# A change to a kernel

A Trainium2 kernel in Tile. Each change is traced through the code before it is run; then its result is given, and at the end why.

## The inputs

From the reference program:

~~~python
D_MODEL = 1024
BATCH = 1
SEQ = 1024
DEPTH = 1
N_META = 16
BLOCK = 128
META_PAD = BLOCK - N_META
RET_HEADS = 4
RET_DK = D_MODEL // 8
RET_DV = D_MODEL // 4
DIFF_HEADS = 8
DIFF_HD = D_MODEL // 16
DIFF_VD = 2 * DIFF_HD
CONV_WIDTH = D_MODEL
CONV_K = 3
N_BRANCH = 3
BRANCH_W = D_MODEL
D_FF = 4 * D_MODEL
EPS = 1e-6
NEG_INF = -1e30
IN_WIDTHS = (RET_HEADS * RET_DK, RET_HEADS * RET_DK, RET_HEADS * RET_DV, RET_HEADS * RET_DV,
             2 * DIFF_HEADS * DIFF_HD, 2 * DIFF_HEADS * DIFF_HD, DIFF_HEADS * DIFF_VD,
             CONV_WIDTH, CONV_WIDTH, CONV_WIDTH, N_BRANCH * D_MODEL)
D_IN = sum(IN_WIDTHS)
kernel_name = "hybrid_retention_diffattn_shortconv_block"
_drawn_inputs = setup_inputs
def setup_inputs(seed: int = 0) -> dict:
    key = jax.random.key(seed)
    ks = jax.random.split(key, 13)
    nrm = jax.random.normal
    f32 = jnp.float32
    return {
        "x": nrm(ks[0], (BATCH, SEQ, D_MODEL), f32),
        "meta_tokens": nrm(ks[1], (N_META, D_MODEL), f32),
        "norm1_w": 1.0 + 0.02 * nrm(ks[2], (DEPTH, D_MODEL), f32),
        "w_in": nrm(ks[3], (DEPTH, D_MODEL, D_IN), f32) * D_MODEL ** -0.5,
        "conv_w": nrm(ks[4], (DEPTH, CONV_K, CONV_WIDTH), f32) * CONV_K ** -0.5,
        "diff_lambda": 0.1 * nrm(ks[5], (DEPTH, 4, DIFF_HD), f32),
        "diff_subln_w": 1.0 + 0.02 * nrm(ks[6], (DEPTH, DIFF_VD), f32),
        "w_branch": nrm(ks[7], (DEPTH, N_BRANCH, BRANCH_W, D_MODEL), f32) * BRANCH_W ** -0.5,
        "w_out": nrm(ks[8], (DEPTH, D_MODEL, D_MODEL), f32) * D_MODEL ** -0.5,
        "norm2_w": 1.0 + 0.02 * nrm(ks[9], (DEPTH, D_MODEL), f32),
        "w_up": nrm(ks[10], (DEPTH, D_MODEL, D_FF), f32) * D_MODEL ** -0.5,
        "w_down": nrm(ks[11], (DEPTH, D_FF, D_MODEL), f32) * D_FF ** -0.5,
        "final_norm_w": 1.0 + 0.02 * nrm(ks[12], (D_MODEL,), f32),
    }
def setup_inputs(seed=0):
    import zlib
    import numpy as np
    out = dict(_drawn_inputs(seed))
    spreads = {}
    factors = {'diff_subln_w': 7.148, 'norm2_w': 3.545, 'final_norm_w': 2.875}
    for name, (base, spread) in spreads.items():
        noise = np.random.default_rng([zlib.crc32(name.encode()), seed]).standard_normal(out[name].shape)
        drawn = base * np.exp(spread * noise) if base else spread * noise
        out[name] = __import__('jax').numpy.asarray(drawn.astype(out[name].dtype))
    for name, factor in factors.items():
        out[name] = (out[name] * factor).astype(out[name].dtype)
    return out
~~~

## The kernel

This version passes the check below. Parts that the changes do not touch are left out, as marked.

~~~python
import math
from contextlib import ExitStack
import numpy as np
import concourse.bacc as bacc
import concourse.bass as bass
import concourse.tile as tile
from concourse import mybir
from concourse._compat import with_exitstack
from concourse.bass_utils import run_bass_kernel_spmd
F32 = mybir.dt.float32
F32R = mybir.dt.float32r
I32 = mybir.dt.int32
AF = mybir.ActivationFunctionType
ALU = mybir.AluOpType
P = 128
D = 1024
SEQ = 1024
META = 16
T = SEQ + META
KT = D // P
FF = 4 * D
EPS = 1e-6
NEG = -1e30
LAM_INIT = 0.8 - 0.6 * math.exp(-0.3 * 0)
RH = 4
DH = 8
G_RQ, G_RK, G_RV, G_RG = 0, 4, 8, 16
G_DQ, G_DK, G_DV = 24, 32, 40
G_CB, G_CC, G_CX, G_GATE = 48, 56, 64, 72
CH_ALL = ((0, 348), (348, 346), (694, 346))
CH_TOK = ((META, 512), (META + 512, 512))
CH_CONV = ((META - 2, 342), (META + 340, 342), (META + 682, 342))
V_N1, V_N2, V_FN, V_CONV, V_SUB = 0, 8, 16, 24, 48
# ... lines 34 to 39 stand in the diff
    for i in range(k):
        w = -(-(n - c) // (k - i))
        w += w % 2
        w = min(w, n - c)
        out.append((c, w))
        c += w
    return out
@with_exitstack
def trunk_kernel(ctx: ExitStack, tc, x, w_in, w_branch, w_out, w_up, w_down, vecs, lam_in, consts, y):
    nc = tc.nc
    PSUM = bass.MemoryType.PSUM
    cp = ctx.enter_context(tc.tile_pool(name="cp", bufs=1))
    wp = ctx.enter_context(tc.tile_pool(name="wp", bufs=3))
    sp = ctx.enter_context(tc.tile_pool(name="sp", bufs=1))
    sm = ctx.enter_context(tc.tile_pool(name="sm", bufs=6))
    ps = ctx.enter_context(tc.tile_pool(name="ps", bufs=1, space=PSUM))
    dp = ctx.enter_context(tc.tile_pool(name="dp", bufs=1, space=bass.MemoryType.DRAM))
    SLOTS = {"H": 16, "A": 6, "Q": 4, "B": 4, "S": 2, "C": 8, "t2": 7, "R": 1}
    PSB = {"mm": 3, "s": 2, "t": 2, "o": 1}
    uid = [0]
    def slot(tag, shape, dt=F32):
        uid[0] += 1
        return sp.tile(shape, dt, tag=tag, bufs=SLOTS[tag], name=f"{tag}{uid[0]}")
    def bank(tag):
        uid[0] += 1
        return ps.tile([P, 512], F32, tag=tag, bufs=PSB[tag], name=f"p{tag}{uid[0]}")
    def small(shape, tag, dt=F32, bufs=4):
        uid[0] += 1
        return sm.tile(shape, dt, tag=tag, bufs=bufs, name=f"{tag}{uid[0]}")
    def dram(shape):
        uid[0] += 1
        return dp.tile(shape, F32, tag=f"d{uid[0]}", name=f"d{uid[0]}")
    v = nc.vector
    a = nc.scalar
    def f32(ap):
# ... lines 75 to 87 stand in the diff
    def rt(col, h, n=P):
# ... lines 89 to 97 stand in the diff
        a.copy(out=hi, in_=src)
        (eng or v).tensor_tensor(out=lo, in0=src, in1=f32(hi), op=ALU.subtract)
    HW = D // 2
    def weights(src, tag=None):
        out = []
        with tc.high_priority():
            for z in range(2):
                uid[0] += 1
                raw = wp.tile([P, HW], F32, tag="raw", name=f"raw{uid[0]}")
                nc.sync.dma_start(out=raw, in_=src[:, z * HW:(z + 1) * HW])
                if tag is None:
                    hi = wp.tile([P, HW], F32R, tag="whi", name=f"whi{uid[0]}")
                    lo = wp.tile([P, HW], F32R, tag="wlo", name=f"wlo{uid[0]}")
                else:
                    both = slot(tag, [P, 2, HW], F32R)
                    hi, lo = both[:, 0], both[:, 1]
                split(raw, hi, lo, nc.gpsimd)
                out.append((hi, lo))
        return out
    def kstep(pt, wt, xs, i, c0, w, start, stop):
        hi, lo = wt[i // 4]
        s = slice((i % 4) * P, (i % 4 + 1) * P)
        xh, xl = xs[i]
        nc.tensor.matmul(pt, lhsT=hi[:, s], rhs=xh[:, c0:c0 + w], start=start, stop=False)
        nc.tensor.matmul(pt, lhsT=hi[:, s], rhs=xl[:, c0:c0 + w], start=False, stop=False)
        nc.tensor.matmul(pt, lhsT=lo[:, s], rhs=xh[:, c0:c0 + w], start=False, stop=stop)
    def gemm(wt, xs, c0, w, tag="mm"):
        pt = bank(tag)[:, 0:w]
        n = len(xs)
        for i in range(n):
            kstep(pt, wt, xs, i, c0, w, i == 0, i == n - 1)
        return pt
    def gemm2(wt, xs):
        pts = [bank("mm") for _ in range(2)]
        n = len(xs)
        for i in range(n):
            for j in range(2):
                kstep(pts[j], wt, xs, i, j * 512, 512, i == 0, i == n - 1)
        return pts
    def rstd_from(ssq, n, r, u):
        a.activation(out=r, in_=ssq, func=AF.Ln, scale=1.0 / n, bias=epst)
        a.activation(out=r, in_=r, func=AF.Exp, scale=-0.5)
        v.scalar_tensor_tensor(out=u, in0=ssq, scalar=n * EPS, in1=r, op0=ALU.add, op1=ALU.mult)
        v.scalar_tensor_tensor(out=u, in0=u, scalar=-0.5 / n, in1=r, op0=ALU.mult, op1=ALU.mult)
        v.scalar_tensor_tensor(out=r, in0=u, scalar=1.5, in1=r, op0=ALU.add, op1=ALU.mult)
        return r
    def split_scaled(src, scale, hi, lo):
        a.activation(out=hi, in_=src, func=AF.Copy, scale=scale)
        v.scalar_tensor_tensor(out=lo, in0=src, scalar=scale, in1=f32(hi), op0=ALU.mult, op1=ALU.subtract)
    xr = [slot("C", [P, T]) for _ in range(KT)]
# ... lines 148 to 151 left out
    H = [(slot("H", [P, T], F32R), slot("H", [P, T], F32R)) for _ in range(KT)]
    R = slot("R", [P, T])
    def first_groups(g0, g1):
# ... lines 155 to 157 left out
        wts = [weights(w_in[g0])]
        load_x(range(1, 3))
        wts.append(weights(w_in[g1]))
        load_x(range(3, KT))
        pts = [[bank("mm") for _ in range(3)], [bank("s"), bank("s"), bank("t")]]
        def step(j, i):
            for (c0, w), pt in zip(CH_ALL, pts[j]):
                kstep(pt[:, 0:w], wts[j], H, i, c0, w, i == 0, i == KT - 1)
        for k in range(KT):
            split_scaled(xr[k], vec[:, V_N1 + k:V_N1 + k + 1], H[k][0], H[k][1])
# ... lines 168 to 170 left out
            a.activation(out=xr[k], in_=xr[k], func=AF.Square)
            if 0 < k < KT - 1:
                v.tensor_tensor(out=xr[0], in0=xr[0], in1=xr[k], op=ALU.add)
        for (c0, w), tag in zip(CH_ALL, ("o", "t", "o")):
            c = slice(c0, c0 + w)
            ssq = bank(tag)[:, 0:w]
            v.tensor_tensor(out=xr[0][:, c], in0=xr[0][:, c], in1=xr[KT - 1][:, c], op=ALU.add)
            nc.tensor.matmul(ssq, lhsT=ones, rhs=xr[0][:, c], start=True, stop=True)
            rstd_from(ssq, D, R[:, c], slot("t2", [P, w]))
        for k in (KT - 2, KT - 1):
            step(1, k)
        return [[pt[:, 0:w] for (c0, w), pt in zip(CH_ALL, pp)] for pp in pts]
    def scaled(out, pt, c0, w):
        v.tensor_tensor(out=out, in0=pt, in1=R[:, c0:c0 + w], op=ALU.mult)
    def lambdas():
        lamt = slot("t2", [P, 320])
        nc.sync.dma_start(out=lamt[:, 0:256], in_=lam_in)
        lp = lamt[:, 256:320]
        ls = small([P, 4], "ls", bufs=1)
        for i in range(2):
            v.tensor_tensor(out=lp, in0=lamt[:, i * 128:i * 128 + 64], in1=lamt[:, i * 128 + 64:i * 128 + 128], op=ALU.mult)
            v.tensor_reduce(out=ls[:, i:i + 1], in_=lp, axis=mybir.AxisListType.X, op=ALU.add)
        a.activation(out=ls[:, 2:4], in_=ls[:, 0:2], func=AF.Exp)
        v.tensor_tensor(out=nlam, in0=ls[:, 3:4], in1=ls[:, 2:3], op=ALU.subtract)
        v.tensor_scalar(out=nlam, in0=nlam, scalar1=-LAM_INIT, scalar2=None, op0=ALU.add)
        v.tensor_scalar(out=wsub, in0=vec[:, V_SUB:V_SUB + 1], scalar1=1.0 - LAM_INIT, scalar2=None, op0=ALU.mult)
    dT = [dram([P, SEQ]) for _ in range(KT)]
    cT = [dram([P, SEQ]) for _ in range(KT)]
    rT = [dram([P, SEQ]) for _ in range(KT)]
    def meta_stack(dst, src, first, scale=None):
        n = src.shape[-1]
        order = (0, 32, 64)
        hi_rows = (0, 64) if first else (0, 32)
        lo_row = 32 if first else 64
        for r0 in hi_rows:
            if scale is None:
                a.copy(out=dst[r0:r0 + META, 0:n], in_=src)
            else:
                a.activation(out=dst[r0:r0 + META, 0:n], in_=src, func=AF.Copy, scale=scale)
        if scale is None:
            v.tensor_tensor(out=dst[lo_row:lo_row + META, 0:n], in0=src, in1=f32(dst[0:META, 0:n]), op=ALU.subtract)
# ... lines 212 to 218 stand in the diff
            nc.sync.dma_start(out=cst, in_=consts)
            lambdas()
        else:
            wt = weights(w_in[G_DK + h])
            kp = (gemm(wt, H, c0, w) for c0, w in CH_ALL)
        kh0 = slot("A", [P, T], F32R)
        kh1 = slot("A", [P, T], F32R)
        kl = slot("A", [P, T], F32R)
        for (c0, w), pt in zip(CH_ALL, kp):
            c = slice(c0, c0 + w)
            kt = slot("t2", [P, w])
            scaled(kt, pt, c0, w)
            a.copy(out=kh0[0:64, c], in_=kt[0:64])
# ... lines 232 to 242 stand in the diff
            qt = slot("t2", [P, w])
            v.scalar_tensor_tensor(out=qt, in0=pt, scalar=qs, in1=R[:, c0:c0 + w], op0=ALU.mult, op1=ALU.mult)
            a.copy(out=q0[0:64, c], in_=qt[0:64])
# ... lines 246 to 338 stand in the diff
        wt = weights(w_in[G_CC + f])
# ... lines 340 to 414 stand in the diff
            for c0, w in CH_TOK:
                pt = gemm(wt, H, c0, w)
                yc = yt[z][:, c0 - META:c0 - META + w]
                gt = slot("t2", [P, w])
                sg = slot("t2", [P, w])
                scaled(gt, pt, c0, w)
# ... lines 421 to 442 stand in the diff
                c = half * 4 + i
                nc.tensor.matmul(sps[:, i * P:(i + 1) * P], lhsT=k32[:, META + c * P:META + (c + 1) * P],
                                 rhs=q32[:, c * P:(c + 1) * P], start=True, stop=True)
            ptf = slot("t2", [P, 4, P])
# ... lines 447 to 506 stand in the diff
    for br, src in ((2, cT), (1, dT), (0, rT)):
        def gate(f):
            if f >= KT:
                return None
            wt = weights(w_in[G_GATE + br * KT + f])
            out = []
            for c0, w in CH_TOK:
                pt = gemm(wt, H, c0, w)
                gt = slot("t2", [P, 512])
                scaled(gt, pt, c0, w)
                sig = a.activation(out=gt, in_=gt, func=AF.Sigmoid)
                last_sig[0] = sig
                out.append(gt)
            return out
        O = []
        def operands(ks):
            for k in ks:
                oh = slot(otags[2 * k], [P, SEQ], F32R)
                ol = slot(otags[2 * k + 1], [P, SEQ], F32R)
                for j in range(2):
                    uid[0] += 1
                    c = slice(j * 512, (j + 1) * 512)
                    raw = wp.tile([P, HW], F32, tag="raw", name=f"or{uid[0]}")
                    nc.sync.dma_start(out=raw, in_=src[k][:, c])
                    split(raw, oh[:, c], ol[:, c])
                O.append((oh, ol))
        gq = [gate(0)]
        operands(range(0, 4))
        gq.append(gate(1))
        operands(range(4, 8))
        for f in range(KT):
            gts = gq[f]
            wt = weights(w_branch[br * KT + f])
            if M[f] is None:
                M[f] = slot("C", [P, SEQ])
            if f == KT - 1:
                pts = gemm2(wt, O)
            else:
                pts = [gemm(wt, O, i * 512, 512) for i in range(2)]
            for i, pt in enumerate(pts):
                mc = M[f][:, i * 512:(i + 1) * 512]
                if br == 2:
                    v.tensor_tensor(out=mc, in0=pt, in1=gts[i], op=ALU.mult)
                else:
                    v.tensor_tensor(out=gts[i], in0=pt, in1=gts[i], op=ALU.mult)
                    v.tensor_tensor(out=mc, in0=mc, in1=gts[i], op=ALU.add)
            gq.append(gate(f + 2))
# ... lines 554 to 556 left out
    for k in range(KT):
        mh = slot("H", [P, SEQ], F32R)
        ml = slot("H", [P, SEQ], F32R)
        split(M[k], mh, ml)
        MO.append((mh, ml))
    X2, H2 = [], []
    acc = [None, None]
    for f in range(KT):
        wt = weights(w_out[f])
        x2 = slot("C", [P, SEQ])
        h2 = (slot(otags[2 * f], [P, SEQ], F32R), slot(otags[2 * f + 1], [P, SEQ], F32R))
        for i in range(2):
            uid[0] += 1
            c = slice(i * 512, (i + 1) * 512)
            raw = wp.tile([P, HW], F32, tag="raw", name=f"xr{uid[0]}")
            nc.sync.dma_start(out=raw, in_=x[:, f, META + i * 512:META + i * 512 + 512])
            pt = gemm(wt, MO, i * 512, 512)
            v.tensor_tensor(out=x2[:, c], in0=pt, in1=raw, op=ALU.add)
# ... lines 575 to 577 left out
    def sum_squares(c0, w):
        acc = slot("t2", [P, w])
        for k in range(KT):
# ... lines 581 to 583 left out
            else:
                sq = slot("t2", [P, w])
                a.activation(out=sq, in_=xc, func=AF.Square)
                v.tensor_tensor(out=acc, in0=acc, in1=sq, op=ALU.add)
        ssq = bank("o")[:, 0:w]
        nc.tensor.matmul(ssq, lhsT=ones, rhs=acc, start=True, stop=True)
        return ssq
    R2 = slot("R", [P, SEQ])
    for i in range(2):
        ssq = sum_squares(i * 512, 512)
        rstd_from(ssq, D, R2[:, i * 512:(i + 1) * 512], slot("t2", [P, 512]))
    NG = FF // (4 * P)
    def mlp_up(g):
        us = []
        for j in range(4):
            wt = weights(w_up[4 * g + j])
# ... lines 600 to 611 left out
        pt = gemm([wt], us, c0, w)
        xc = X2[f][:, c0:c0 + w]
        v.tensor_tensor(out=xc, in0=pt, in1=xc, op=ALU.add)
    def last_down(wts, us, c0, w):
        acc, tail = None, []
        for f in range(KT):
            down_acc(wts[f // 2][f % 2], us, f, c0, w)
            xc = X2[f][:, c0:c0 + w]
            sq = slot("t2", [P, w])
# ... lines 621 to 629 left out
    def finish(c0, w, parts):
        ssq = bank("o")[:, 0:w]
# ... lines 632 to 635 left out
        for j in range(KT // n):
            ot = slot("B", [P, n, w])
            for k in range(n):
                eng = nc.gpsimd if (n * j + k) % 4 == 3 else v
                eng.tensor_tensor(out=ot[:, k], in0=X2[n * j + k][:, c0:c0 + w], in1=r, op=ALU.mult)
            nc.sync.dma_start(out=y[:, n * j:n * j + n, c0:c0 + w], in_=ot)
    us = mlp_up(0)
    for g in range(NG):
        nus = mlp_up(g + 1) if g + 1 < NG else None
        if g + 1 < NG:
            for fp in range(4):
                wt = weights(w_down[4 * g + fp])
                for z in range(2):
                    for i in range(2):
                        down_acc(wt[z], us, 2 * fp + z, i * 512, 512)
        else:
            wts = [weights(w_down[4 * g + fp], tag="H") for fp in range(4)]
            todo = []
            for c0, w in ((0, 512), (512, 256), (768, 256)):
                todo.append((c0, w, last_down(wts, us, c0, w)))
                if len(todo) > 1:
                    finish(*todo.pop(0))
            finish(*todo.pop(0))
        us = nus
def shape_consts():
    i = np.arange(P, dtype=np.float64)[:, None]
    j = np.arange(T, dtype=np.float64)[None, :]
    dist = META + 7 * P + i - j
    z = np.where(dist >= 0, -dist, NEG)
    ident = np.eye(P)
# ... lines 666 to 669 left out
    for h in range(RH):
        lg = math.log1p(-2.0 ** (-5.0 - h))
        cols[:, R_GK + h] = np.exp(-lg * (r + 1)) * sc
        cols[:, R_KD + h] = np.exp(lg * (P - 1 - r)) * sc
        cols[:META, R_KM + h] = np.exp(lg * (META - 1 - r[:META])) * sc
        cols[:, R_S + h] = np.exp(lg * (r + 1))
        cols[:, R_S2 + h] = np.exp(2 * lg * (r + 1))
    return np.concatenate([z, ident, mask, cols], axis=1).astype(np.float32)
# ... lines 678 to 680 left out
def kernel(x, meta_tokens, norm1_w, w_in, conv_w, diff_lambda, diff_subln_w, w_branch, w_out,
           norm2_w, w_up, w_down, final_norm_w):
    g = [np.asarray(t) for t in (x, meta_tokens, norm1_w, w_in, conv_w, diff_lambda, diff_subln_w, w_branch,
                                 w_out, norm2_w, w_up, w_down, final_norm_w)]
    x, meta_tokens, norm1_w, w_in, conv_w, diff_lambda, diff_subln_w, w_branch, w_out, norm2_w, w_up, w_down, final_norm_w = g
    xt = np.concatenate([meta_tokens, x[0]], axis=0).T
    col = lambda t: t.reshape(KT, P).T
# ... lines 688 to 691 left out
    arrays = {
        "xt": xt.reshape(KT, P, T).transpose(1, 0, 2),
        "w_in": tile_cols(w_in[0]),
        "w_branch": np.concatenate([tile_cols(w_branch[0, i]) for i in range(3)], axis=0),
        "w_out": tile_cols(w_out[0]),
        "w_up": tile_cols(w_up[0]),
        "w_down": wd,
        "vecs": vecs,
        "lam": np.broadcast_to(diff_lambda[0].reshape(1, 256), (P, 256)),
        "consts": shape_consts(),
    }
    arrays = {k: np.ascontiguousarray(t) for k, t in arrays.items()}
# ... lines 704 to 710 stand in the diff
    return np.ascontiguousarray(yt.transpose(1, 0, 2).reshape(D, SEQ).T).reshape(1, SEQ, D)
~~~

## The check

Each version is built for the chip and then run in the instruction-level simulator with its race detector on. The run must end, and the outputs must be finite and agree with the reference within bounds. A version can fail by a data race, a semaphore race, a deadlock, NaN or inf, wrong values, a read of memory that it has not written, or a refusal by the build. The simulator fills memory that was never written with NaN and refuses most reads of bytes that still belong to an earlier tile. Tile gives a tile its slot at its first write; tiles of one tag take their slots in the order in which the code first writes them, while other ready work may be reordered; a deadlock over slots is found when the kernel is built.

## Change 1, to the kernel above

~~~diff
--- before.py
+++ after.py
@@ -34,6 +34,8 @@
 R_GK, R_KD, R_KM, R_S, R_S2 = 0, 4, 8, 12, 16
 C_Z, C_ID, C_MASK, C_RT = 0, T, T + P, T + 2 * P
 C_W = T + 2 * P + 20
+ATT_WAITS = (0, 1, 1, 1, 1, 2, 2, 2, 1, 1, 2, 2)
+RET_WAITS = (2, 1, 2, 1, 2, 1, 2, 1, 2)
 def split_cols(n):
     k = max(1, -(-n // 512))
     out, c = [], 0
@@ -75,13 +77,12 @@
         return ap.bitcast(F32)
     cst = cp.tile([P, C_W], F32, name="cst")
     vec = cp.tile([P, 49], F32, name="vec")
-    ones = cp.tile([P, P], F32, name="ones")
-    zero = cp.tile([P, P], F32, name="zero")
+    onesr = cp.tile([P, P], F32R, name="onesr")
     epst = cp.tile([P, 1], F32, name="epst")
     wsub = cp.tile([P, 1], F32, name="wsub")
     nlam = cp.tile([P, 1], F32, name="nlam")
     ma = [cp.tile([96, 256], F32R, name=f"ma{i}") for i in range(1)]
-    vm = [cp.tile([96, P], F32R, name=f"vm{i}") for i in range(1)]
+    vm = [cp.tile([96, P], F32R, name=f"vm{i}") for i in range(2)]
     ident = cst[:, C_ID:C_ID + P]
     mask = cst[:, C_MASK:C_MASK + P]
     zb = cst[:, C_Z:C_Z + T]
@@ -89,9 +90,9 @@
         return cst[0:n, C_RT + col + h:C_RT + col + h + 1]
     with tc.high_priority():
         a.preload_act_table_set("natural_log_exp_and_others")
+    v.memset(epst, EPS)
+    ones = f32(onesr)
     v.memset(ones, 1.0)
-    v.memset(epst, EPS)
-    v.memset(zero, 0.0)
     for t in ma + vm:
         v.memset(f32(t), 0.0)
     def split(src, hi, lo, eng=None):
@@ -212,7 +213,14 @@
         else:
             v.scalar_tensor_tensor(out=dst[lo_row:lo_row + META, 0:n], in0=src, scalar=scale,
                                    in1=f32(dst[0:META, 0:n]), op0=ALU.mult, op1=ALU.subtract)
-    def diff_dense(h):
+    def transpose_pairs(src, ncol, each):
+        for half in range(2):
+            tp = bank("t")
+            for i in range(4):
+                c0 = META + (half * 4 + i) * P
+                nc.tensor.transpose(tp[:, i * P:(i + 1) * P], src[:, c0:c0 + P], ident)
+            each(half, tp)
+    def diff_dense(h, out):
         qs = 0.125 * 2.0 ** (h + 1)
         if h == 0:
             kp, vp = first_groups(G_DK, G_DV)
@@ -232,11 +240,22 @@
             a.copy(out=kh1[64:128, c], in_=kt[64:128])
             v.tensor_tensor(out=kl[0:64, c], in0=kt[0:64], in1=f32(kh0[0:64, c]), op=ALU.subtract)
             v.tensor_tensor(out=kl[64:128, c], in0=kt[64:128], in1=f32(kh1[64:128, c]), op=ALU.subtract)
-        nc.sync.dma_start(out=f32(kh0[64:128, :]), in_=f32(kh0[0:64, :]))
-        nc.sync.dma_start(out=f32(kh1[0:64, :]), in_=f32(kh1[64:128, :]))
+            if c0 + w == T:
+                nc.sync.dma_start(out=f32(kh0[64:128, :]), in_=f32(kh0[0:64, :]))
+                nc.sync.dma_start(out=f32(kh1[0:64, :]), in_=f32(kh1[64:128, :]))
+            yield
+        if h > 0:
+            wt = weights(w_in[G_DV + h])
+            vp = (gemm(wt, H, c0, w) for c0, w in CH_ALL)
+        vf = slot("B", [P, T])
+        for (c0, w), pt in zip(CH_ALL, vp):
+            scaled(vf[:, c0:c0 + w], pt, c0, w)
+            yield
         wt = weights(w_in[G_DQ + h])
         q0 = slot("Q", [P, SEQ], F32R)
         q1 = slot("Q", [P, SEQ], F32R)
+        vh = slot("C", [P, SEQ], F32R)
+        vl = slot("C", [P, SEQ], F32R)
         for c0, w in CH_TOK:
             pt = gemm(wt, H, c0, w)
             c = slice(c0 - META, c0 - META + w)
@@ -246,93 +265,102 @@
             a.copy(out=q1[64:128, c], in_=qt[64:128])
             v.tensor_tensor(out=q0[64:128, c], in0=qt[0:64], in1=f32(q0[0:64, c]), op=ALU.subtract)
             v.tensor_tensor(out=q1[0:64, c], in0=qt[64:128], in1=f32(q1[64:128, c]), op=ALU.subtract)
-        if h > 0:
-            wt = weights(w_in[G_DV + h])
-            vp = (gemm(wt, H, c0, w) for c0, w in CH_ALL)
-        vf = slot("B", [P, T])
-        for (c0, w), pt in zip(CH_ALL, vp):
-            scaled(vf[:, c0:c0 + w], pt, c0, w)
-        vh = slot("C", [P, SEQ], F32R)
-        vl = slot("C", [P, SEQ], F32R)
-        tp = bank("t")
-        nc.tensor.transpose(tp[0:META, 0:P], vf[:, 0:META], ident)
-        meta_stack(vm[0], tp[0:META, 0:P], False)
-        for half in range(2):
-            tp = bank("t")
-            for i in range(4):
-                c0 = META + (half * 4 + i) * P
-                nc.tensor.transpose(tp[:, i * P:(i + 1) * P], vf[:, c0:c0 + P], ident)
-            split(tp, vh[:, half * 512:half * 512 + 512], vl[:, half * 512:half * 512 + 512])
-        return (q0, q1), (kh0, kh1), kl, vh, vl
+            if c0 == META:
+                tp = bank("t")
+                nc.tensor.transpose(tp[0:META, 0:P], vf[:, 0:META], ident)
+                meta_stack(vm[h % 2], tp[0:META, 0:P], False)
+                transpose_pairs(vf, P, lambda i, tp: split(tp, vh[:, i * 512:i * 512 + 512], vl[:, i * 512:i * 512 + 512]))
+            yield
+        out.append(((q0, q1), (kh0, kh1), kl, vh, vl))
     def diff_attn(h, ops):
         q, kh, kl, vh, vl = ops
         slope = 2.0 ** -(h + 1)
         o32 = slot("C", [P, SEQ])
-        for g in range(4):
-            att = []
-            for b in (2 * g + 1, 2 * g + 2):
-                n = META + P * b
-                qc = slice((b - 1) * P, b * P)
-                off = (8 - b) * P
-                st = small([P, 2], "st")
-                pr = []
-                for m in range(2):
-                    pt = slot("B" if m == 0 else "S", [P, n])
-                    pr.append(pt)
-                    rows = slice(64 * m, 64 * m + 64)
-                    mx = None
-                    for c0, w in split_cols(n):
-                        sps = bank("s")
-                        cw = max(w, 256)
-                        c = slice(c0, c0 + cw)
-                        nc.tensor.matmul(sps[:, 0:cw], lhsT=q[m][:, qc], rhs=kh[m][:, c], start=True, stop=False)
-                        nc.tensor.matmul(sps[:, 0:cw], lhsT=q[m][rows, qc], rhs=kl[rows, c], start=False, stop=True)
-                        mn = small([P, 1], "mx", bufs=8)
-                        v.tensor_tensor_reduce(out=pt[:, c0:c0 + w], in0=sps[:, 0:w], in1=zb[:, off + c0:off + c0 + w],
-                                               scale=1.0, scalar=(-3.0e38 if mx is None else mx),
-                                               op0=ALU.add, op1=ALU.max, accum_out=mn)
-                        mx = mn
-                    nb = small([P, 1], "nb")
-                    v.tensor_scalar(out=nb, in0=mx, scalar1=-slope, scalar2=None, op0=ALU.mult)
-                    a.activation(out=pt, in_=pt, func=AF.Exp, scale=slope, bias=nb, accum_out=st[:, m:m + 1])
-                rs = small([P, 2], "rs")
-                v.reciprocal(out=rs, in_=st)
-                v.tensor_scalar(out=pr[1], in0=pr[1], scalar1=rs[:, 1:2], scalar2=nlam, op0=ALU.mult, op1=ALU.mult)
-                v.scalar_tensor_tensor(out=pr[0], in0=pr[0], scalar=rs[:, 0:1], in1=pr[1], op0=ALU.mult, op1=ALU.add)
-                att.append(pr[0])
+        def logits(b, m, st):
+            n = META + P * b
+            qc = slice((b - 1) * P, b * P)
+            off = (8 - b) * P
+            pt = slot("B" if m == 0 else "S", [P, n])
+            rows = slice(64 * m, 64 * m + 64)
+            mx = None
+            for c0, w in split_cols(n):
+                sps = bank("s")
+                cw = max(w, 256)
+                c = slice(c0, c0 + cw)
+                nc.tensor.matmul(sps[:, 0:cw], lhsT=q[m][:, qc], rhs=kh[m][:, c], start=True, stop=False)
+                nc.tensor.matmul(sps[:, 0:cw], lhsT=q[m][rows, qc], rhs=kl[rows, c], start=False, stop=True)
+                mn = small([P, 1], "mx", bufs=8)
+                v.tensor_tensor_reduce(out=pt[:, c0:c0 + w], in0=sps[:, 0:w], in1=zb[:, off + c0:off + c0 + w],
+                                       scale=1.0, scalar=(-3.0e38 if mx is None else mx),
+                                       op0=ALU.add, op1=ALU.max, accum_out=mn)
+                mx = mn
+            nb = small([P, 1], "nb")
+            v.tensor_scalar(out=nb, in0=mx, scalar1=-slope, scalar2=None, op0=ALU.mult)
+            a.activation(out=pt, in_=pt, func=AF.Exp, scale=slope, bias=nb, accum_out=st[:, m:m + 1])
+            return pt
+        def combine(p0, p1, st):
+            rs = small([P, 2], "rs")
+            v.reciprocal(out=rs, in_=st)
+            v.tensor_scalar(out=p1, in0=p1, scalar1=rs[:, 1:2], scalar2=nlam, op0=ALU.mult, op1=ALU.mult)
+            v.scalar_tensor_tensor(out=p0, in0=p0, scalar=rs[:, 0:1], in1=p1, op0=ALU.mult, op1=ALU.add)
+        def values(g, att):
             op = bank("o")[:, 0:256]
             tp = bank("t")
             for i in range(2):
                 nc.tensor.transpose(tp[0:META, i * P:(i + 1) * P], att[i][:, 0:META], ident)
             meta_stack(ma[0], tp[0:META, 0:256], True)
-            nc.tensor.matmul(op, lhsT=vm[0], rhs=ma[0], start=True, stop=False)
+            nc.tensor.matmul(op, lhsT=vm[h % 2], rhs=ma[0], start=True, stop=False)
             for p in range(g + 1):
                 tp = bank("t")
-                for tt in range(2):
-                    t = 2 * p + tt
-                    for i in range(2):
-                        masked = p == g and tt == 1 and i == 0
-                        src = zero if masked else att[i][:, META + t * P:META + (t + 1) * P]
-                        nc.tensor.transpose(tp[:, tt * 256 + i * P:tt * 256 + (i + 1) * P], src, ident)
                 ah = slot("t2", [P, 512], F32R)
                 al = slot("t2", [P, 512], F32R)
-                split(tp, ah, al)
+                z = P if p == g else 0
+                if z:
+                    nc.gpsimd.memset(f32(ah[:, 0:P]), 0.0)
+                    nc.gpsimd.memset(f32(al[:, 0:P]), 0.0)
+                for tt in range(2):
+                    for i in range(2):
+                        if z and tt == 1 and i == 0:
+                            continue
+                        c0 = META + (2 * p + tt) * P
+                        d0 = (1 - tt) * 256 + i * P
+                        nc.tensor.transpose(tp[:, d0:d0 + P], att[i][:, c0:c0 + P], ident)
+                split(tp[:, z:512], ah[:, z:512], al[:, z:512])
                 for tt in range(2):
                     t = slice((2 * p + tt) * P, (2 * p + tt + 1) * P)
-                    c = slice(tt * 256, tt * 256 + 256)
+                    c = slice((1 - tt) * 256, (1 - tt) * 256 + 256)
                     last = p == g and tt == 1
                     nc.tensor.matmul(op, lhsT=vh[:, t], rhs=ah[:, c], start=False, stop=False)
                     nc.tensor.matmul(op, lhsT=vh[:, t], rhs=al[:, c], start=False, stop=False)
                     nc.tensor.matmul(op, lhsT=vl[:, t], rhs=ah[:, c], start=False, stop=last)
             a.copy(out=o32[:, g * 256:(g + 1) * 256], in_=op)
-            if g % 2 == 1:
-                c = slice((g - 1) * 256, (g + 1) * 256)
-                sq = slot("t2", [P, 512])
-                a.activation(out=sq, in_=o32[:, c], func=AF.Square)
-                ssq = bank("t")
-                nc.tensor.matmul(ssq, lhsT=ones, rhs=sq, start=True, stop=True)
-                r = rstd_from(ssq, P, slot("t2", [P, 512]), sq)
-                v.scalar_tensor_tensor(out=o32[:, c], in0=o32[:, c], scalar=wsub, in1=r, op0=ALU.mult, op1=ALU.mult)
+        def subnorm(g):
+            oc = o32[:, g * 256:(g + 1) * 256]
+            wk = slot("t2", [P, 2, 256])
+            sq = slot("t2", [P, 2, 256], F32R)
+            a.activation(out=wk[:, 0], in_=oc, func=AF.Square)
+            split(wk[:, 0], sq[:, 0], sq[:, 1])
+            ssq = bank("t")[:, 0:256]
+            nc.tensor.matmul(ssq, lhsT=onesr, rhs=sq[:, 0], start=True, stop=False)
+            nc.tensor.matmul(ssq, lhsT=onesr, rhs=sq[:, 1], start=False, stop=True)
+            r = rstd_from(ssq, P, wk[:, 0], wk[:, 1])
+            v.scalar_tensor_tensor(out=oc, in0=oc, scalar=wsub, in1=r, op0=ALU.mult, op1=ALU.mult)
+        waits = ATT_WAITS
+        att = []
+        for b in range(1, 9):
+            st = small([P, 2], "st")
+            p0 = logits(b, 0, st)
+            p1 = logits(b, 1, st)
+            combine(p0, p1, st)
+            att.append(p0)
+            yield waits[b - 1]
+            if b % 2 == 0:
+                g = b // 2 - 1
+                values(g, att[-2:])
+                if g > 0:
+                    subnorm(g - 1)
+                yield waits[8 + g]
+        subnorm(3)
         nc.gpsimd.dma_start(out=dT[h], in_=o32)
     def conv(f):
         u = slot("C", [P, SEQ + 2])
@@ -340,75 +368,71 @@
         for c0, w in CH_CONV:
             pt = gemm(wt, H, c0, w)
             scaled(u[:, c0 - 14:c0 - 14 + w], pt, c0, w)
+            yield
         wt = weights(w_in[G_CX + f])
         for c0, w in CH_CONV:
             pt = gemm(wt, H, c0, w)
             uc = u[:, c0 - 14:c0 - 14 + w]
             v.tensor_tensor(out=uc, in0=pt, in1=uc, op=ALU.mult)
             nc.gpsimd.tensor_tensor(out=uc, in0=uc, in1=R[:, c0:c0 + w], op=ALU.mult)
+            yield
+        yield from conv_out(f, u)
+    def conv_out(f, u):
+        wt = weights(w_in[G_CB + f])
         yt = slot("C", [P, SEQ])
         cw = [vec[:, V_CONV + 3 * f + i:V_CONV + 3 * f + i + 1] for i in range(3)]
-        v.tensor_scalar(out=yt, in0=u[:, 0:SEQ], scalar1=cw[0], scalar2=None, op0=ALU.mult)
-        v.scalar_tensor_tensor(out=yt, in0=u[:, 1:SEQ + 1], scalar=cw[1], in1=yt, op0=ALU.mult, op1=ALU.add)
-        v.scalar_tensor_tensor(out=yt, in0=u[:, 2:SEQ + 2], scalar=cw[2], in1=yt, op0=ALU.mult, op1=ALU.add)
-        wt = weights(w_in[G_CB + f])
         for c0, w in CH_TOK:
             pt = gemm(wt, H, c0, w)
-            yc = yt[:, c0 - META:c0 - META + w]
+            t0 = c0 - META
+            yc = yt[:, t0:t0 + w]
+            v.tensor_scalar(out=yc, in0=u[:, t0:t0 + w], scalar1=cw[0], scalar2=None, op0=ALU.mult)
+            v.scalar_tensor_tensor(out=yc, in0=u[:, t0 + 1:t0 + 1 + w], scalar=cw[1], in1=yc, op0=ALU.mult, op1=ALU.add)
+            v.scalar_tensor_tensor(out=yc, in0=u[:, t0 + 2:t0 + 2 + w], scalar=cw[2], in1=yc, op0=ALU.mult, op1=ALU.add)
             v.tensor_tensor(out=yc, in0=pt, in1=yc, op=ALU.mult)
             nc.gpsimd.tensor_tensor(out=yc, in0=yc, in1=R[:, c0:c0 + w], op=ALU.mult)
-        nc.gpsimd.dma_start(out=cT[f], in_=yt)
-    for h in range(DH):
-        ops = diff_dense(h)
-        diff_attn(h, ops)
-        conv(h)
-    def ret_dense(h):
+            if c0 != META:
+                nc.gpsimd.dma_start(out=cT[f], in_=yt)
+            yield
+    def ret_dense(h, out):
         wt = weights(w_in[G_RK + h])
         k32 = slot("A", [P, T])
         for c0, w in CH_ALL:
             pt = gemm(wt, H, c0, w)
             scaled(k32[:, c0:c0 + w], pt, c0, w)
-        kth = slot("Q", [P, SEQ], F32R)
-        ktl = slot("Q", [P, SEQ], F32R)
-        tp = bank("t")
-        nc.tensor.transpose(tp[0:META, 0:P], k32[:, 0:META], ident)
-        meta_stack(vm[0], tp[0:META, 0:P], False, scale=rt(R_KM, h, META))
-        for half in range(2):
-            tp = bank("t")
-            for i in range(4):
-                c0 = META + (half * 4 + i) * P
-                nc.tensor.transpose(tp[:, i * P:(i + 1) * P], k32[:, c0:c0 + P], ident)
-            c = slice(half * 512, half * 512 + 512)
-            a.activation(out=kth[:, c], in_=tp, func=AF.Copy, scale=rt(R_KD, h))
-            v.scalar_tensor_tensor(out=ktl[:, c], in0=tp, scalar=rt(R_KD, h), in1=f32(kth[:, c]),
-                                   op0=ALU.mult, op1=ALU.subtract)
+            yield
         wt = weights(w_in[G_RQ + h])
         q32 = slot("A", [P, SEQ])
-        qh = slot("Q", [P, SEQ], F32R)
-        ql = slot("Q", [P, SEQ], F32R)
         for c0, w in CH_TOK:
             pt = gemm(wt, H, c0, w)
-            c = slice(c0 - META, c0 - META + w)
-            scaled(q32[:, c], pt, c0, w)
-            split(q32[:, c], qh[:, c], ql[:, c])
+            scaled(q32[:, c0 - META:c0 - META + w], pt, c0, w)
+            yield
         vt = [[slot("C", [P, 4, 256], F32R) for _ in range(2)] for _ in range(2)]
+        def turn(z, vf):
+            tp = bank("t")
+            nc.tensor.transpose(tp[0:META, 0:P], vf[:, 0:META], ident)
+            mv = tp[0:META, 0:P]
+            if h == 0 and z == 0:
+                mv = slot("t2", [META, P])
+                a.copy(out=mv, in_=tp[0:META, 0:P])
+                late.append(lambda: meta_stack(ma[0][:, 0:P], mv, True))
+            else:
+                meta_stack(ma[0][:, z * P:(z + 1) * P], mv, True)
+            def put_v(i, tp):
+                split(tp.rearrange("p (c v) -> p c v", v=P), vt[i][0][:, :, z * P:(z + 1) * P], vt[i][1][:, :, z * P:(z + 1) * P])
+            transpose_pairs(vf, P, put_v)
+        prev = None
         for z in range(2):
             wt = weights(w_in[G_RV + 2 * h + z])
             vf = slot("B", [P, T])
             for c0, w in CH_ALL:
                 pt = gemm(wt, H, c0, w)
                 scaled(vf[:, c0:c0 + w], pt, c0, w)
-            tp = bank("t")
-            nc.tensor.transpose(tp[0:META, 0:P], vf[:, 0:META], ident)
-            meta_stack(ma[0][:, z * P:(z + 1) * P], tp[0:META, 0:P], True)
-            for half in range(2):
-                tp = bank("t")
-                for i in range(4):
-                    c0 = META + (half * 4 + i) * P
-                    nc.tensor.transpose(tp[:, i * P:(i + 1) * P], vf[:, c0:c0 + P], ident)
-                tpv = tp.rearrange("p (c v) -> p c v", v=P)
-                split(tpv, vt[half][0][:, :, z * P:(z + 1) * P], vt[half][1][:, :, z * P:(z + 1) * P])
-        return q32, qh, ql, k32, kth, ktl, vt
+                if prev is not None and c0 == 0:
+                    turn(0, prev)
+                yield
+            prev = vf
+        out.append((q32, k32, vt))
+        late.append(lambda: turn(1, prev))
     def ret_gate(h, yt):
         for z in range(2):
             wt = weights(w_in[G_RG + 2 * h + z])
@@ -421,22 +445,31 @@
                 a.activation(out=sg, in_=gt, func=AF.Sigmoid)
                 v.tensor_tensor(out=yc, in0=yc, in1=gt, op=ALU.mult)
                 v.tensor_tensor(out=yc, in0=yc, in1=sg, op=ALU.mult)
-            nc.gpsimd.dma_start(out=rT[2 * h + z], in_=yt[z])
+                if c0 != META:
+                    nc.gpsimd.dma_start(out=rT[2 * h + z], in_=yt[z])
+                yield
     def mm3(out, l, r, start, stop):
         nc.tensor.matmul(out, lhsT=l[0], rhs=r[0], start=start, stop=False)
         nc.tensor.matmul(out, lhsT=l[0], rhs=r[1], start=False, stop=False)
         nc.tensor.matmul(out, lhsT=l[1], rhs=r[0], start=False, stop=stop)
-    def ret_core(h, ops):
-        q32, qh, ql, k32, kth, ktl, vt = ops
-        gam = 1.0 - 2.0 ** (-5.0 - h)
+    def ret_core(h, ops, yt):
+        q32, k32, vt = ops
+        qh = slot("Q", [P, SEQ], F32R)
+        ql = slot("Q", [P, SEQ], F32R)
+        kth = slot("Q", [P, SEQ], F32R)
+        ktl = slot("Q", [P, SEQ], F32R)
+        def put_k(i, tp):
+            c = slice(i * 512, i * 512 + 512)
+            a.activation(out=kth[:, c], in_=tp, func=AF.Copy, scale=rt(R_KD, h))
+            v.scalar_tensor_tensor(out=ktl[:, c], in0=tp, scalar=rt(R_KD, h), in1=f32(kth[:, c]),
+                                   op0=ALU.mult, op1=ALU.subtract)
+        tp = bank("t")
+        nc.tensor.transpose(tp[0:META, 0:P], k32[:, 0:META], ident)
+        meta_stack(vm[h % 2], tp[0:META, 0:P], False, scale=rt(R_KM, h, META))
+        transpose_pairs(k32, P, put_k)
+        split(q32, qh, ql)
         sdec = math.exp(P * math.log1p(-2.0 ** (-5.0 - h)))
-        up = bank("s")[:, 0:256]
-        nc.tensor.matmul(up, lhsT=vm[0], rhs=ma[0], start=True, stop=True)
-        st = slot("t2", [P, 256])
-        a.copy(out=st, in_=up)
-        sh = slot("S", [P, 2, 256], F32R)
-        split(st, sh[:, 0], sh[:, 1])
-        yt = [slot("A", [P, SEQ]) for _ in range(2)]
+        pts = []
         for half in range(2):
             sps = bank("s")
             for i in range(4):
@@ -447,60 +480,106 @@
             v.scalar_tensor_tensor(out=ptf, in0=sps.rearrange("p (c i) -> p c i", i=P), scalar=rt(R_GK, h),
                                    in1=mask.unsqueeze(1).broadcast_to([P, 4, P]), op0=ALU.mult, op1=ALU.mult)
             ptr = slot("B", [P, 2, 4, P], F32R)
-            pth, ptl = ptr[:, 0], ptr[:, 1]
-            split(ptf, pth, ptl)
-            for i in range(4):
-                c = half * 4 + i
-                cs = slice(c * P, (c + 1) * P)
-                vc = (vt[half][0][:, i], vt[half][1][:, i])
-                if c % 2 == 0:
-                    yp = bank("o")
-                yo = yp[:, (c % 2) * 256:(c % 2) * 256 + 256]
-                mm3(yo, (pth[:, i], ptl[:, i]), vc, True, False)
-                mm3(yo, (qh[:, cs], ql[:, cs]), (sh[:, 0], sh[:, 1]), False, True)
-                if c < 7:
-                    up = bank("s")[:, 0:256]
-                    mm3(up, (kth[:, cs], ktl[:, cs]), vc, True, True)
-                    nst = slot("t2", [P, 256])
-                    v.scalar_tensor_tensor(out=nst, in0=st, scalar=sdec, in1=up, op0=ALU.mult, op1=ALU.add)
-                    sh = slot("S", [P, 2, 256], F32R)
-                    split(nst, sh[:, 0], sh[:, 1])
-                    st = nst
-                if c % 2 == 1:
-                    bs = small([P, 2, 6], "bs")
-                    mv = small([P, 2, 2], "mv")
-                    ysb = slot("t2", [P, 2, 256])
-                    ypv = yp.rearrange("p (c v) -> p c v", v=256)
-                    a.copy(out=ysb, in_=ypv)
-                    for j in range(2):
-                        v.bn_stats(out=bs[:, j], in_=ysb[:, j])
-                        v.bn_aggr(out=mv[:, j], in_=bs[:, j])
-                    av = small([P, 2, 1], "av")
-                    v.tensor_scalar(out=av, in0=mv[:, :, 1:2], scalar1=rt(R_S2, h), scalar2=EPS, op0=ALU.mult, op1=ALU.add)
-                    it = small([P, 2, 1], "it", dt=I32)
-                    v.tensor_scalar(out=it, in0=av.bitcast(I32), scalar1=1, scalar2=None, op0=ALU.logical_shift_right)
-                    v.tensor_scalar(out=it, in0=it, scalar1=-1, scalar2=0x5f3759df, op0=ALU.mult, op1=ALU.add)
-                    rr = it.bitcast(F32)
-                    tt = small([P, 2, 1], "tt")
-                    for _ in range(4):
-                        v.tensor_tensor(out=tt, in0=rr, in1=rr, op=ALU.mult)
-                        v.scalar_tensor_tensor(out=tt, in0=tt, scalar=-0.5, in1=av, op0=ALU.mult, op1=ALU.mult)
-                        v.scalar_tensor_tensor(out=rr, in0=tt, scalar=1.5, in1=rr, op0=ALU.add, op1=ALU.mult)
-                    v.tensor_scalar(out=rr, in0=rr, scalar1=rt(R_S, h), scalar2=None, op0=ALU.mult)
-                    for j in range(2):
-                        v.tensor_scalar(out=ysb[:, j], in0=ysb[:, j], scalar1=mv[:, j, 0:1], scalar2=rr[:, j],
-                                        op0=ALU.subtract, op1=ALU.mult)
-                    tp = bank("t")
-                    for z in range(2):
-                        for j in range(2):
-                            nc.tensor.transpose(tp[:, (2 * z + j) * P:(2 * z + j + 1) * P], ysb[:, j, z * P:(z + 1) * P], ident)
-                    for z in range(2):
-                        a.copy(out=yt[z][:, (c - 1) * P:(c + 1) * P], in_=tp[:, z * 256:z * 256 + 256])
-        return yt
+            split(ptf, ptr[:, 0], ptr[:, 1])
+            pts.append(ptr)
+        yield RET_WAITS[0]
+        up = bank("s")[:, 0:256]
+        nc.tensor.matmul(up, lhsT=vm[h % 2], rhs=ma[0], start=True, stop=True)
+        st = slot("t2", [P, 256])
+        a.copy(out=st, in_=up)
+        sh = slot("S", [P, 2, 256], F32R)
+        split(st, sh[:, 0], sh[:, 1])
+        yt += [slot("A", [P, SEQ]) for _ in range(2)]
+        def turn(c, ysb):
+            tp = bank("t")
+            for z in range(2):
+                for j in range(2):
+                    nc.tensor.transpose(tp[:, (2 * z + j) * P:(2 * z + j + 1) * P], ysb[:, j, z * P:(z + 1) * P], ident)
+            for z in range(2):
+                a.copy(out=yt[z][:, c * P:(c + 2) * P], in_=tp[:, z * 256:z * 256 + 256])
+        pend = []
+        for c in range(8):
+            half, i = c // 4, c % 4
+            cs = slice(c * P, (c + 1) * P)
+            vc = (vt[half][0][:, i], vt[half][1][:, i])
+            if c % 2 == 0:
+                yp = bank("o")
+            yo = yp[:, (c % 2) * 256:(c % 2) * 256 + 256]
+            if c < 7:
+                up = bank("s")[:, 0:256]
+                mm3(up, (kth[:, cs], ktl[:, cs]), vc, True, True)
+                nst = slot("t2", [P, 256])
+                v.scalar_tensor_tensor(out=nst, in0=st, scalar=sdec, in1=up, op0=ALU.mult, op1=ALU.add)
+                nsh = slot("S", [P, 2, 256], F32R)
+                split(nst, nsh[:, 0], nsh[:, 1])
+            mm3(yo, (pts[half][:, 0, i], pts[half][:, 1, i]), vc, True, False)
+            mm3(yo, (qh[:, cs], ql[:, cs]), (sh[:, 0], sh[:, 1]), False, True)
+            if c < 7:
+                st, sh = nst, nsh
+            if c % 2 == 1:
+                bs = small([P, 2, 6], "bs")
+                mv = small([P, 2, 2], "mv")
+                ysb = slot("t2", [P, 2, 256])
+                a.copy(out=ysb, in_=yp.rearrange("p (c v) -> p c v", v=256))
+                for j in range(2):
+                    v.bn_stats(out=bs[:, j], in_=ysb[:, j])
+                    v.bn_aggr(out=mv[:, j], in_=bs[:, j])
+                av = small([P, 2, 1], "av")
+                v.tensor_scalar(out=av, in0=mv[:, :, 1:2], scalar1=rt(R_S2, h), scalar2=EPS, op0=ALU.mult, op1=ALU.add)
+                it = small([P, 2, 1], "it", dt=I32)
+                v.tensor_scalar(out=it, in0=av.bitcast(I32), scalar1=1, scalar2=None, op0=ALU.logical_shift_right)
+                v.tensor_scalar(out=it, in0=it, scalar1=-1, scalar2=0x5f3759df, op0=ALU.mult, op1=ALU.add)
+                rr = it.bitcast(F32)
+                tt = small([P, 2, 1], "tt")
+                for _ in range(4):
+                    v.tensor_tensor(out=tt, in0=rr, in1=rr, op=ALU.mult)
+                    v.scalar_tensor_tensor(out=tt, in0=tt, scalar=-0.5, in1=av, op0=ALU.mult, op1=ALU.mult)
+                    v.scalar_tensor_tensor(out=rr, in0=tt, scalar=1.5, in1=rr, op0=ALU.add, op1=ALU.mult)
+                v.tensor_scalar(out=rr, in0=rr, scalar1=rt(R_S, h), scalar2=None, op0=ALU.mult)
+                for j in range(2):
+                    v.tensor_scalar(out=ysb[:, j], in0=ysb[:, j], scalar1=mv[:, j, 0:1], scalar2=rr[:, j],
+                                    op0=ALU.subtract, op1=ALU.mult)
+                pend.append((c - 1, ysb))
+            yield RET_WAITS[1 + c]
+            if c % 2 == 0 and pend:
+                turn(*pend.pop(0))
+        turn(*pend.pop(0))
+    def chain(*gens):
+        for g in gens:
+            yield from g
+    def weave(core, fill):
+        for n in core:
+            for _ in range(n):
+                next(fill, None)
+        for _ in fill:
+            pass
+    def call_late():
+        while late:
+            late.pop(0)()
+        return
+        yield
+    late = []
+    box = []
+    for _ in diff_dense(0, box):
+        pass
+    for h in range(DH):
+        ops = box.pop(0)
+        nxt = diff_dense(h + 1, box) if h + 1 < DH else ret_dense(0, box)
+        weave(diff_attn(h, ops), chain(nxt, conv(h)))
+    prev = None
     for h in range(RH):
-        ops = ret_dense(h)
-        yt = ret_core(h, ops)
-        ret_gate(h, yt)
+        call = list(call_late())
+        ops = box.pop(0)
+        yt = []
+        fill = []
+        if prev is not None:
+            fill.append(ret_gate(h - 1, prev))
+        if h + 1 < RH:
+            fill.append(ret_dense(h + 1, box))
+        weave(ret_core(h, ops, yt), chain(*fill))
+        prev = yt
+    for _ in ret_gate(RH - 1, prev):
+        pass
     last_sig = [None]
     M = [None] * KT
     otags = ["Q"] * 4 + ["B"] * 4 + ["S"] * 2 + ["A"] * 6
@@ -704,7 +783,7 @@
     nc = bacc.Bacc("TRN2", target_bir_lowering=False, num_devices=1)
     aps = [nc.dram_tensor(k, t.shape, F32, kind="ExternalInput").ap() for k, t in arrays.items()]
     out = nc.dram_tensor("y", (P, KT, SEQ), F32, kind="ExternalOutput").ap()
-    with tile.TileContext(nc) as tc:
+    with tile.TileContext(nc, schedule_with_timeline_sim=True) as tc:
         trunk_kernel(tc, *aps, out)
     r = run_bass_kernel_spmd(nc, [arrays], core_ids=[0])
     yt = r.results[0]["y"]
~~~

### Trace

1. Inventory, in diff order.
- `ATT_WAITS` (12 entries) and `RET_WAITS` (9) are added.
- `ones` becomes a view of `onesr` (F32R), `zero` goes, and `vm` becomes two tiles.
- `transpose_pairs` is added. `diff_dense` becomes a generator with V before Q; for h > 0 it uses tags A, B, Q, C, t2 and banks mm, t.
- `diff_attn` splits into `logits`, `combine`, `values`, `subnorm`. The masked block is now zeroed in `ah`/`al`, with columns swapped by `(1 - tt) * 256`.
- `conv` becomes a generator, with the convolution done per 512 columns.
- `ret_dense` delays work through `late`. `ret_gate` yields. `ret_core` takes over the Q-tag tiles and delays its output transposes.
- `weave`, `chain` and `call_late` drive it all. `TileContext` gets `schedule_with_timeline_sim=True`.

2. Constants. `ones = f32(onesr)` precedes `v.memset(ones, 1.0)`, so both views are written before any matmul. Writing F32R storage through an F32 view is what `v.memset(f32(t), 0.0)` already did for matmul operands. `vm[1]` is zeroed by the `ma + vm` loop. Bytes per partition: `ones`, `zero`, one `vm` = 1536; now `onesr` 512 + two `vm` 1024 = 1536.
The large tags add up to H 66560, A 24960, Q 16384, B 16640, S 8320, C 33280, t2 14336, R 4160, wp 18432 = 203072; `cst` 5264, `vec` 196, and `ma`, `vm`, `onesr` 2560 bring 211092. The bound is about 212992. No tag maximum grows (`wk` and `sq` are 2048, `ptr` 4096), so the net growth is zero.

3. Values block. Are the swapped columns consistent? For p == g: tt=0 lands at 256:512, tt=1,i=1 at 128:256, and tt=1,i=0 is skipped. `split(tp[:, z:512], ...)` with z=128 reads only transposed columns, and the two gpsimd memsets write 0:128 of `ah` and `al` in SBUF, legal for GpSimd. The matmul slice `(1 - tt) * 256` matches. For p < g, z=0 and all four blocks are written. At g=0, att[0] has n=144 and its block is 16:144, inside. At g=3, att[0] has n=912 and its last block is 784:912. No unwritten byte is read.

4. `subnorm`. `wk[:, 0]` holds the square, is split into `sq`, then is overwritten by Ln in `rstd_from`; Tile orders that write after the read. Two matmuls, start then stop, use one 256-column group in its own t bank. high+low of the square times 1.0 keeps the precision. It is called for g-1 after `values(g)`, then `subnorm(3)` before the DMA of `o32`: all four are normalised.

5. `vm` and `ma` under weaving. Does the next head overwrite meta data in use? `diff_dense(h+1)` writes `vm[(h+1) % 2]` while `values` reads `vm[h % 2]`. Head 7 reads `vm[1]`; `ret_core(0)` writes `vm[0]`. `ma[0]` is single: `ret_dense(0)` must not touch it during head 7, and there z=0 is copied to `mv` and deferred, while z=1 is the deferred `turn(1, prev)`. For later heads `turn(0)` writes `ma[0]` at fill step 9 of `ret_dense` (3 K, 2 Q, 3 V, then the first of z=1). `ret_core` emits its matmul on `ma[0]` after only `RET_WAITS[0]` = 2 fill steps, so the read precedes the write in code order and Tile keeps it.

6. Tag C (8 slots), head 7. Live: vh, vl, o32, four `vt`, then u and yt: nine names. When? Yields in order are 0,1,1,1,1,1,1,2,2,2,2,2, a total of 16. `ret_dense(0)` takes 11 steps. After b=8 the total is 14, so conv steps 1 to 3 have written u: 7 + 1 = 8, exactly full. yt is first written at conv step 7, after `values(3)` has released vh and vl. It fits. For heads 0 to 6: 2 + 1 + 2 + 2 = 7. In retention: four `vt` plus the next four = 8, with the older set dead by the following head.

7. Tag A (6). Head h holds 3 and head h+1 takes 3. `ret_core` reads `k32` and `q32` only before its first yield, so yt(h-1) 2, yt(h) 2 and the next k32/q32 2 give 6. At h=0: k32(1) may come before yt(0), and the total still ends at 4.
Tag Q: 2 + 2 in attention; in `ret_core` 4, allocated after head 7 or the previous core is done.
Tag B (4): two `p0` plus one or two vf. In retention: two `ptr`, vf0 and vf1 = 4; vf1's last read is in `call_late`, before the next `ptr`.
Tag S: sh and nsh = 2, the older one's last read being the same trip's `mm3(yo, (qh...` before the next nsh.

8. Tag t2 (7). `mv` is held from step 9 of `ret_dense(0)` to `call_late`, while many newer t2 tiles pass. Would rotation block? Slots come from a free pool; the unchanged `sum_squares` likewise keeps `acc` while more tiles cycle. Beside `mv`, at most ah, al, or wk, sq, and one or two scratch tiles are live. In retention: st, nst, one pending ysb, gt, sg = 5. `pend` never holds more than one, since each even c turns it.

9. PSUM. Fill work uses mm and t; the core's held banks are `yp` in o, across one yield, and nothing in the fill takes o. At head 0, kp is three mm banks and vp is s, s, t; all are read before the transposes and before `logits`. In `yp`, the even chunk's group closes before the odd chunk's start. The Trainium skill's PSUM page says `first_mm` clears the bank's bits, not its data, so the closed half survives. The reordered `up` group lies in an s bank.

10. Retention recurrence. At c the update forms `nst` from st and `up`, yet yo uses the old `sh`, and `st, sh = nst, nsh` follows. c=0 uses the meta state, c=7 the state after chunk 6: the former meaning. `yt +=` extends the caller's list, so `ret_gate(h - 1, prev)` sees both tiles, fully turned before the core ended.

11. Conv. `u` columns run 0:342, 342:684, 684:1026, complete before `conv_out`; the last read is 514:1026. The DMA comes after the second half. K's two mirror DMAs fire at 694 + 346 = 1040 = T, after every chunk.

12. Generators. `call_late` is a generator because of the trailing `yield`, and `list` runs it. `weave` drains the fill, so `box` is filled before each pop. The weight pool sees one fill at a time. Whether the omitted lines use `zero` cannot be seen, nor can the builder's treatment of the new `TileContext` keyword.

13. Weighing. The riskiest access is `ma[0]` written by `turn` for the next retention head; `RET_WAITS[0]` of 2 against step 9 closes it, as does `late.append` at head 0. One of the tightest slot counts is C at exactly 8. No fault follows from the printed lines; the forecast is a pass, with residual risk in the scheduler keyword.

Verdict before the run: it passes the check (chance of passing: 82 in 100).

### Result

The version passed the check.

## Why change 1 passed

A near version deadlocked:

~~~text
DeadlockException: Deadlock detected!
Tile Q1556_8061 (needed by I-8101, InstActivation from kernel.py::408) is waiting for a slot of tag 'Q' of pool 'sp' (bufs=4); all of that tag's slots are held by Q1402_7243, Q1403_7244, Q1554_8059, Q1555_8060.
Tile pt1563_8111 (needed by I-8112, InstMatmult from kernel.py::310) is waiting for a slot of tag 't' of pool 'ps' (bufs=2); all of that tag's slots are held by pt1560_8096, pt1561_8103.
Tile ps1604_8284 (needed by I-8285, InstMatmult from kernel.py::290) is waiting for a slot of tag 's' of pool 'ps' (bufs=2); all of that tag's slots are held by ps1598_8270, ps1600_8275.
[cut]
~~~

From that version to this one (the hunks that bear on the fault; 3 others are left out):

~~~diff
--- before.py
+++ after.py
@@ -400,23 +403,7 @@
         wt = weights(w_in[G_RQ + h])
         q32 = slot("A", [P, SEQ])
-        qh = slot("Q", [P, SEQ], F32R)
-        ql = slot("Q", [P, SEQ], F32R)
-        kth = slot("Q", [P, SEQ], F32R)
-        ktl = slot("Q", [P, SEQ], F32R)
-        def put_k(i, tp):
-            c = slice(i * 512, i * 512 + 512)
-            a.activation(out=kth[:, c], in_=tp, func=AF.Copy, scale=rt(R_KD, h))
-            v.scalar_tensor_tensor(out=ktl[:, c], in0=tp, scalar=rt(R_KD, h), in1=f32(kth[:, c]),
-                                   op0=ALU.mult, op1=ALU.subtract)
         for c0, w in CH_TOK:
             pt = gemm(wt, H, c0, w)
-            c = slice(c0 - META, c0 - META + w)
-            scaled(q32[:, c], pt, c0, w)
-            split(q32[:, c], qh[:, c], ql[:, c])
-            if c0 == META:
-                tp = bank("t")
-                nc.tensor.transpose(tp[0:META, 0:P], k32[:, 0:META], ident)
-                meta_stack(vm[h % 2], tp[0:META, 0:P], False, scale=rt(R_KM, h, META))
-                transpose_pairs(k32, P, put_k)
+            scaled(q32[:, c0 - META:c0 - META + w], pt, c0, w)
             yield
         vt = [[slot("C", [P, 4, 256], F32R) for _ in range(2)] for _ in range(2)]
@@ -439,5 +432,5 @@
                 yield
             prev = vf
-        out.append((q32, qh, ql, k32, kth, ktl, vt))
+        out.append((q32, k32, vt))
         late.append(lambda: turn(1, prev))
     def ret_gate(h, yt):
@@ -461,5 +454,19 @@
         nc.tensor.matmul(out, lhsT=l[1], rhs=r[0], start=False, stop=stop)
     def ret_core(h, ops, yt):
-        q32, qh, ql, k32, kth, ktl, vt = ops
+        q32, k32, vt = ops
+        qh = slot("Q", [P, SEQ], F32R)
+        ql = slot("Q", [P, SEQ], F32R)
+        kth = slot("Q", [P, SEQ], F32R)
+        ktl = slot("Q", [P, SEQ], F32R)
+        def put_k(i, tp):
+            c = slice(i * 512, i * 512 + 512)
+            a.activation(out=kth[:, c], in_=tp, func=AF.Copy, scale=rt(R_KD, h))
+            v.scalar_tensor_tensor(out=ktl[:, c], in0=tp, scalar=rt(R_KD, h), in1=f32(kth[:, c]),
+                                   op0=ALU.mult, op1=ALU.subtract)
+        tp = bank("t")
+        nc.tensor.transpose(tp[0:META, 0:P], k32[:, 0:META], ident)
+        meta_stack(vm[h % 2], tp[0:META, 0:P], False, scale=rt(R_KM, h, META))
+        transpose_pairs(k32, P, put_k)
+        split(q32, qh, ql)
         sdec = math.exp(P * math.log1p(-2.0 ** (-5.0 - h)))
         pts = []
~~~

The easiest place to break is tag `Q`, `"Q": 4`, while head 7's attention is woven with `ret_dense(0, box)`. Head 7 keeps `q0` and `q1` until `logits(8, ...)`. The near version also wrote `qh`, `ql`, `kth` and `ktl` inside `ret_dense`: six tiles for four slots.

The message shows the result. `Q1556`, likely `kth` from the order of the names, waits, while the four slots are held by `Q1402`, `Q1403` (likely `q0`, `q1`) and `Q1554`, `Q1555` (likely `qh`, `ql`). By the same count `pt1560` and `pt1561` are the two halves of `transpose_pairs(k32, P, put_k)`, whose evacuation needs `kth`. They hold both `t` banks, so `pt1563`, likely the first transpose bank in `values(1)`, cannot start. `values` then cannot free the probability tiles. Later logits back up with both `s` banks held, so `q0` and `q1` are never released. The link from `s` back to `B` or `S` is inferred, as the message is cut there.

The passing kernel hands over `out.append((q32, k32, vt))` and makes the four `Q` tiles at the head of `ret_core`, emitted after the weave that holds all of head 7's `logits`. The deciding rule, that a tile waits until a slot of its tag is free, is shown by the message; the counts come from the code. The build stopped, so no program reached a chip.

The trace in hindsight. The forecast was right. Step 7 decided it: "in `ret_core` 4, allocated after head 7 or the previous core is done". That is the difference from the near version, though the step did not follow how a late `Q` slot would pin both `t` banks, and step 13 ranked `ma[0]` as riskier. Recounted: the `ATT_WAITS` total is 16, 14 after b=8, `ret_dense` takes 11 steps, tag C peaks at 8, and the bytes listed in step 2 come to 211092. Step 12 left two matters open, the use of `zero` in left-out lines and the `schedule_with_timeline_sim=True` keyword; the pass settles that neither breaks the build or the check.

To carry over. When the next phase's preparation is woven into a running phase, count each tag's slots over both phases together, and check whether a tile kept waiting for a slot leaves PSUM banks full that the running phase needs in order to release that slot.
